# A change to a kernel

A Trainium2 kernel in Tile. Each change is traced through the code before it is run; then its result is given, and at the end why.

## The inputs

From the reference program:

~~~python
D_MODEL = 1024
BATCH = 1
SEQ = 1024
DEPTH = 2
N_MIXERS = 2
N_A_LAYERS = (DEPTH + N_MIXERS - 1) // N_MIXERS
N_B_LAYERS = DEPTH // N_MIXERS
SSM_EXPAND = 2
D_INNER = SSM_EXPAND * D_MODEL
HEAD_DIM = 64
N_HEADS = D_INNER // HEAD_DIM
N_GROUPS = 4
HEADS_PER_GROUP = N_HEADS // N_GROUPS
D_STATE = 128
SSM_CONV = 4
CONV_DIM = D_INNER + 2 * N_GROUPS * D_STATE
D_IN_PROJ = 2 * D_INNER + 2 * N_GROUPS * D_STATE + N_HEADS
CHUNK = 128
DT_MIN = 0.001
DT_MAX = 0.1
CONV_KERNEL = 31
D_FF = -(-8 * D_MODEL // (3 * 256)) * 256
EPS = 1e-5
kernel_name = "hybrid_ssd_conformer_trunk"
_drawn_inputs = setup_inputs
def setup_inputs(seed: int = 0) -> dict:
    key = jax.random.key(seed)
    ks = iter(jax.random.split(key, 40))
    def nrm(shape, scale):
        return jax.random.normal(next(ks), shape, jnp.float32) * scale
    na, nb = N_A_LAYERS, N_B_LAYERS
    x = nrm((BATCH, SEQ, D_MODEL), 1.0)
    u = jax.random.uniform(next(ks), (na, N_HEADS), jnp.float32)
    dt0 = jnp.exp(u * (math.log(DT_MAX) - math.log(DT_MIN)) + math.log(DT_MIN))
    dt0 = jnp.maximum(dt0, 1e-4)
    ssm_dt_bias = dt0 + jnp.log(-jnp.expm1(-dt0))
    ssm_a_log = jnp.log(jax.random.uniform(next(ks), (na, N_HEADS), jnp.float32, 1.0, 16.0))
    return {
        "x": x,
        "ssm_norm": 1.0 + nrm((na, D_MODEL), 0.05),
        "ssm_w_in": nrm((na, D_MODEL, D_IN_PROJ), D_MODEL ** -0.5),
        "ssm_conv_w": nrm((na, SSM_CONV, CONV_DIM), SSM_CONV ** -0.5),
        "ssm_conv_b": nrm((na, CONV_DIM), 0.02),
        "ssm_dt_bias": ssm_dt_bias,
        "ssm_a_log": ssm_a_log,
        "ssm_d": 1.0 + nrm((na, N_HEADS), 0.1),
        "ssm_gate_norm": 1.0 + nrm((na, D_INNER), 0.05),
        "ssm_w_out": nrm((na, D_INNER, D_MODEL), D_INNER ** -0.5),
        "cv_norm": 1.0 + nrm((nb, D_MODEL), 0.05),
        "cv_w_pw1": nrm((nb, D_MODEL, 2 * D_MODEL), D_MODEL ** -0.5),
        "cv_b_pw1": nrm((nb, 2 * D_MODEL), 0.02),
        "cv_dw_w": nrm((nb, CONV_KERNEL, D_MODEL), CONV_KERNEL ** -0.5),
        "cv_dw_b": nrm((nb, D_MODEL), 0.02),
        "cv_ln_g": 1.0 + nrm((nb, D_MODEL), 0.05),
        "cv_ln_b": nrm((nb, D_MODEL), 0.02),
        "cv_w_pw2": nrm((nb, D_MODEL, D_MODEL), D_MODEL ** -0.5),
        "cv_b_pw2": nrm((nb, D_MODEL), 0.02),
        "ffn_norm": 1.0 + nrm((DEPTH, D_MODEL), 0.05),
        "ffn_w_gate": nrm((DEPTH, D_MODEL, D_FF), D_MODEL ** -0.5),
        "ffn_w_up": nrm((DEPTH, D_MODEL, D_FF), D_MODEL ** -0.5),
        "ffn_w_down": nrm((DEPTH, D_FF, D_MODEL), D_FF ** -0.5),
        "final_norm": 1.0 + nrm((D_MODEL,), 0.05),
    }
def setup_inputs(seed=0):
    import zlib
    import numpy as np
    out = dict(_drawn_inputs(seed))
    spreads = {}
    factors = {'cv_norm': 2.73, 'cv_b_pw1': 6.642, 'cv_dw_b': 11.923, 'cv_ln_b': 7.398, 'cv_b_pw2': 4.492}
    for name, (base, spread) in spreads.items():
        noise = np.random.default_rng([zlib.crc32(name.encode()), seed]).standard_normal(out[name].shape)
        drawn = base * np.exp(spread * noise) if base else spread * noise
        out[name] = __import__('jax').numpy.asarray(drawn.astype(out[name].dtype))
    for name, factor in factors.items():
        out[name] = (out[name] * factor).astype(out[name].dtype)
    return out
~~~

## The kernel

This version passes the check below. Parts that the changes do not touch are left out, as marked.

~~~python
from collections import deque
from contextlib import ExitStack
import concourse.bass as bass
import concourse.tile as tile
from concourse import mybir
from concourse.masks import make_identity
F32 = mybir.dt.float32
F32R = mybir.dt.float32r
AF = mybir.ActivationFunctionType
ALU = mybir.AluOpType
AX = mybir.AxisListType
PSUM = bass.MemoryType.PSUM
P = 128
L = 1024
D = 1024
T = 512
KD = D // P
NG = 4
NZ = T // P
DFF = 2816
NF = DFF // P
EPS = 1e-5
_PAR = [("ssm_norm", 8), ("conv_w", 96), ("conv_b", 24), ("gate", 16), ("dskip", 16),
        ("cv_norm", 8), ("b_pw1", 16), ("dw_w", 248), ("dw_b", 8), ("ln_g", 8), ("ln_b", 8),
        ("b_pw2", 8), ("ffn_norm", 16), ("final", 8), ("a_log", 32), ("dt_bias", 1)]
PAR_OFF = {}
# ... lines 27 to 30 left out
PAR_N = _o
NBIG = 17
NHALF = 3
NSMALL = 6
AHEAD = 1
BOOST = 60
NR = 2
HALO = 30
TW = HALO + T
HT = T // 2
MM = 0.2315
MH = 0.119
class Slots:
    def __init__(self, pool, prefix, n, shape):
        self.pool, self.prefix, self.shape = pool, prefix, shape
        self.free = deque(range(n))
        self.own = {}
        self.cnt = 0
    def new(self, name, dt=F32):
        assert self.free, [x[2] for x in self.own.values()]
        i = self.free.popleft()
        self.cnt += 1
        t = self.pool.tile(self.shape, dt, tag=f"{self.prefix}{i}", name=f"{name}_{self.prefix}{self.cnt}")
        self.own[id(t)] = (i, t, name)
        return t
    def drop(self, *ts):
        for t in ts:
            i = self.own.pop(id(t))[0]
            self.free.append(i)
class Unit:
    def __init__(self, run, load=None, t=0.0, pre=()):
        self.run, self.load, self.t, self.pre, self.then = run, load, t, pre, None
def weave(main, fill):
    out, n, m, j = [], len(main), len(fill), 0
    for i, f in enumerate(main):
        out.append(f)
        want = (i + 1) * m // n
        out += fill[j:want]
        j = want
    return out
def put(q, *at):
    out = []
    for i in range(len(q) + 1):
        for k, units in at:
            if (k if k >= 0 else len(q) + k) == i:
                out += units
        out += q[i:i + 1]
    return out
def at(units, places):
    return [(p, units[i:i + 1] if i < len(places) - 1 else units[i:]) for i, p in enumerate(places)]
class Trunk:
    def __init__(self, ctx, tc, io):
        self.tc, self.nc, self.io = tc, tc.nc, io
        self.cp = ctx.enter_context(tc.tile_pool(name="cp", bufs=1))
        self.wp = ctx.enter_context(tc.tile_pool(name="wp", bufs=1))
        self.ps = ctx.enter_context(tc.tile_pool(name="ps", bufs=1, space=PSUM))
        self.banks(mm=(0, 1, 2, 3), ss=(4, 5, 6, 7))
        self.big = Slots(self.cp, "b", NBIG, [P, 4, T])
        self.half = Slots(self.cp, "x", NHALF, [P, 4, HT])
        self.small = Slots(self.cp, "s", NSMALL, [P, T])
        self.n = 0
        self.weng = None
    def nm(self, s):
        self.n += 1
        return f"{s}_{self.n}"
    def banks(self, **use):
        self.use, self.turn = use, dict.fromkeys(use, 0)
    def bank(self, tag):
        if tag not in self.use:
            tag = "all" if "all" in self.use else "mm"
        i = self.use[tag][self.turn[tag] % len(self.use[tag])]
        self.turn[tag] += 1
        return self.ps.tile([P, T], F32, tag=f"p{i}", name=self.nm(f"p{i}"))
    def bank2(self):
        return self.bank("all")
    def consts(self):
        nc, cp = self.nc, self.cp
        self.c_sf, self.c_sr = self.big.new("sf"), self.big.new("sr", F32R)
        ff, fr = (x.rearrange("p a t -> p (a t)") for x in (self.c_sf, self.c_sr))
        self.le, self.cw, self.gh, self.ea = ff[:, :P], ff[:, P:P + 120], ff[:, 256:272], ff[:, 272:304]
        self.dtns = [ff[:, 304 + 128 * i:432 + 128 * i] for i in range(2)]
        self.dtk = ff[:, 560:944].rearrange("p (i c) -> p i c", c=128)
        self.raws = [ff[:, 944 + 516 * i:944 + 516 * i + T + 3] for i in range(2)]
        self.gtr, self.sel = fr[:, :P], fr[:, P:P + 512].rearrange("p (q c) -> p q c", c=64)
        self.er = fr[:, 640:1664].rearrange("p (i t) -> p i t", t=T)
        self.dtr = fr[:, 1664:1920].rearrange("p (i c) -> p i c", c=128)
        self.ndt = self.nraw = 0
        self.par = cp.tile([P, PAR_N], F32, name="par")
        nc.sync.dma_start(self.par, self.io["par"])
        self.ident = cp.tile([P, P], F32, name="ident")
        make_identity(nc, self.ident)
        tmp = self.small.new("fill")
        one, gt = tmp[:, :P], tmp[:, P:2 * P]
        nc.gpsimd.memset(one, 1.0)
        self.onesr = cp.tile([P, P], F32R, name="onesr")
        nc.vector.tensor_copy(self.onesr, one)
        self.ones = self.onesr.bitcast(F32)
        nc.gpsimd.affine_select(out=self.le, in_=one, pattern=[[1, P]], compare_op=ALU.is_ge,
                                fill=0.0, base=0, channel_multiplier=-1)
        nc.gpsimd.affine_select(out=gt, in_=one, pattern=[[-1, P]], compare_op=ALU.is_gt,
                                fill=0.0, base=0, channel_multiplier=1)
        nc.vector.tensor_copy(self.gtr, gt)
        self.small.drop(tmp)
    def selects(self):
        nc = self.nc
        tmp = self.small.new("selo")
        selo = tmp.rearrange("h (q c) -> h q c", c=64)
        nc.gpsimd.memset(selo, 1.0)
        for g in range(NG):
            s = selo[32 * g:32 * g + 8]
            nc.gpsimd.affine_select(out=s, in_=s, pattern=[[1, 8], [0, 64]], compare_op=ALU.is_equal,
                                    fill=0.0, base=0, channel_multiplier=-1)
        nc.vector.tensor_copy(self.sel, selo)
        self.small.drop(tmp)
    def halves(self):
        nc, cp = self.nc, self.cp
        o = PAR_OFF["conv_w"]
        nc.vector.tensor_scalar(self.cw, self.par[:, o:o + 120], 0.5, None, op0=ALU.mult)
        self.spare = cp.tile([P, 1], F32, name="spare")
        self.halo = cp.tile([P, 8, HALO], F32, name="halo")
        o = PAR_OFF["gate"]
        nc.vector.tensor_scalar(self.gh, self.par[:, o:o + 16], 0.5, None, op0=ALU.mult)
    def warm(self, n):
        acc = self.bank("mm")
        for _ in range(n):
            self.nc.tensor.matmul(acc[:, :P], self.ones, self.ones, start=True, stop=True)
    def pcol(self, name, i, n=1):
        o = PAR_OFF[name] + i
        return self.par[:, o:o + n]
    def split(self, hi, lo, src, eng=None):
        self.nc.scalar.activation(hi, src, AF.Copy)
        (eng or self.nc.vector).tensor_tensor(lo, src, hi.bitcast(F32), ALU.subtract)
    def weight(self, src, kk, cols=P, into=None):
        nc = self.nc
        st = self.wp.tile([P, 8, P], F32, tag="wst", bufs=2, name=self.nm("wst"))
        stv = st.rearrange("p k c -> p (k c)")[:, :kk * cols].rearrange("p (k c) -> p k c", c=cols)
        nc.sync.dma_start(stv, src)
        out = []
        for k0 in range(0, kk, 4):
            n = min(4, kk - k0)
            if into is None:
                hi = self.wp.tile([P, 4, P], F32R, tag="whi", bufs=4, name=self.nm("whi"))
                lo = self.wp.tile([P, 4, P], F32R, tag="wlo", bufs=4, name=self.nm("wlo"))
            else:
                hi, lo = (into[:, i + k0 // 4].rearrange("p (k c) -> p k c", c=P) for i in (0, 2))
            self.split(hi[:, :n, :cols], lo[:, :n, :cols], stv[:, k0:k0 + n], self.weng)
            out += [(hi[:, k, :cols], lo[:, k, :cols]) for k in range(n)]
        return out
    def gemm(self, acc, w, rhs):
        n, tot = 0, 3 * len(w)
        for (wh, wl), (xh, xl) in zip(w, rhs):
            for a, b in ((wl, xh), (wh, xl), (wh, xh)):
                self.nc.tensor.matmul(acc, a, b, start=n == 0, stop=n == tot - 1)
                n += 1
    def sq_add(self, key, x, pool=False, add=None):
        nc = self.nc
        w = x.shape[-1]
        def square(to):
            if pool:
                nc.gpsimd.tensor_tensor(to, x, x, ALU.mult)
            else:
                nc.scalar.activation(to, x, AF.Square)
        if key not in self.sums:
            self.sums[key] = self.small.new("ssum")
            square(self.sums[key][:, :w])
            return
        s = self.sums[key][:, :w]
        q = self.small.new("sq")
        square(q[:, :w])
        (add or nc.vector).tensor_tensor(s, s, q[:, :w], ALU.add)
        self.small.drop(q)
    def sqrt_table(self, s):
        self.nc.scalar.activation(self.spare, s[:, :1], AF.Sqrt)
    def rstd_a(self, key, n, tag="ss", nz=NZ):
        nc = self.nc
        s = self.sums.pop(key)
        st = self.bank(tag)
        for z in range(nz):
            nc.tensor.matmul(st[:, z:z + 1], s[:, z * P:(z + 1) * P], self.ones[:, :1], start=True, stop=True)
        self.small.drop(s)
        w = self.cp.tile([P, 16], F32, tag="stat", bufs=3, name=self.nm("stat"))
# ... lines 212 to 218 left out
        rh = self.cp.tile([P, NZ], F32R, tag="rh", bufs=3, name=self.nm("rh"))[:, :nz]
        nc.vector.tensor_copy(rh, r)
        nc.vector.tensor_tensor(t, r, rh.bitcast(F32), ALU.subtract)
        dg = self.small.new("dgh", F32R), self.small.new("dgl", F32R)
        id4 = self.ident.unsqueeze(1).to_broadcast([P, nz, P])
# ... lines 224 to 226 left out
        return dg
    def rstd_b(self, dg, tag="ss", nz=NZ):
        bc = self.bank(tag)[:, :nz * P]
        for k, d in enumerate(dg):
            self.nc.tensor.matmul(bc, self.onesr, d[:, :nz * P], start=k == 0, stop=k == 1)
        self.small.drop(*dg)
        return bc
    def hv(self, b):
        return [self.h[b][d // 4][:, d % 4] for d in range(KD)]
    def norm_u(self, b, gname, g0=0, keep=None, pool=(), whole=False):
        nc = self.nc
        st = {}
        def first():
            st["dg"] = self.rstd_a(("h", b), D)
        def second(d0):
            if d0 == 0:
                st["bc"] = self.rstd_b(st["dg"])
                if keep is not None:
                    nc.scalar.activation(keep, st["bc"], AF.Copy)
                if b in self.UB:
                    self.big.drop(*self.UB.pop(b))
                self.U[b], self.UB[b] = [], []
                if whole:
                    self.RU[b] = [self.big.new("ru"), self.big.new("ru")]
            bigs = self.UB[b]
            for d in range(d0, d0 + 2):
                if d % 4 == 0:
                    bigs += [self.big.new("uhi", F32R), self.big.new("ulo", F32R)]
                hi, lo = bigs[-2][:, d % 4], bigs[-1][:, d % 4]
                t = self.RU[b][d // 4][:, d % 4] if whole else self.small.new("un")
                nc.vector.scalar_tensor_tensor(t, self.hv(b)[d], self.pcol(gname, g0 + d), st["bc"],
                                               op0=ALU.mult, op1=ALU.mult)
                self.split(hi, lo, t, nc.gpsimd if d in pool else None)
                if not whole:
                    self.small.drop(t)
                self.U[b].append((hi, lo))
        return [Unit(first)] + [Unit(lambda d=d: second(d)) for d in range(0, KD, 2)]
# ... lines 264 to 276 left out
    def drop_u(self, b):
        return Unit(lambda: self.big.drop(*self.UB.pop(b)))
    def load_x(self, b):
        for q in range(2):
            t = self.cp.tile([P, 4, T], F32, name=f"h{b}{q}")
            self.h[b].append(t)
            for j in range(4):
                self.nc.sync.dma_start(t[:, j], self.io["xT"][4 * q + j, :, b * T:(b + 1) * T])
    def x_sums(self, b):
        for x in self.hv(b):
            self.sq_add(("h", b), x, True, self.nc.gpsimd)
    def mixer_setup(self):
        nc = self.nc
# ... lines 290 to 297 left out
        self.EM = [self.c_em[:, 0], self.c_em[:, 1], self.c_ms[:, 3]]
        self.EB = self.c_em[:, 2:4].rearrange("p a (j z l) -> p (a j) z l", z=2, l=P)
        self.XDT = [self.c_xd[:, 0], self.c_xd[:, 1]]
        self.XDD = [self.c_xd[:, 2], self.c_xd[:, 3]]
        self.CBM, self.BTOK, self.HT = (self.c_ms[:, i] for i in range(3))
        self.nE = self.nA = 0
        self.carry = self.cp.tile([P, 24, 3], F32, name="carry")
        self.XS, self.SZ, self.YN = {}, {}, {}
    def dt_path(self, b, u=None, fac=None):
        st = {}
        def load():
            st["w"] = self.weight(self.io["w_dt"], 8, 32)
        def gemm():
            st["acc"] = self.bank("mm")
            self.gemm(st["acc"][:32], st["w"], self.U[b] if u is None else u)
        return [Unit(gemm, load), Unit(lambda: self.dt_pre(b, st["acc"], fac)), Unit(lambda: self.dt_post(b))]
    def dt_pre(self, b, acc, fac):
# ... lines 315 to 321 left out
        tp = self.bank("ss")
        for z in range(NZ):
            nc.tensor.transpose(tp[:, z * 32:(z + 1) * 32], raw[:32, z * P:(z + 1) * P], self.ident[:32, :32])
        self.small.drop(raw)
        dt = self.dtn = self.dtns[self.ndt % 2]
        self.ndt += 1
        sa, sb = self.small.new("dta"), self.small.new("dtb")
        v, m, e, t = (sa[:, 128 * i:128 * i + 128] for i in range(4))
        t2, p = (sb[:, 128 * i:128 * i + 128] for i in range(2))
        ts, tt, stt = nc.vector.tensor_scalar, nc.vector.tensor_tensor, nc.vector.scalar_tensor_tensor
        nc.vector.tensor_copy(v, tp[:, :128])
        ts(m, v, 0.0, None, op0=ALU.max)
        stt(e, m, -2.0, v, op0=ALU.mult, op1=ALU.add)
        nc.scalar.activation(e, e, AF.Exp)
        ts(t, e, 2.0, None, op0=ALU.add)
        nc.vector.reciprocal(t, t)
        tt(t, t, e, ALU.mult)
        tt(t2, t, t, ALU.mult)
        ts(p, t2, 1.0 / 15, None, op0=ALU.mult)
        for c in (13, 11, 9, 7, 5, 3):
            stt(p, p, 1.0 / c, t2, op0=ALU.add, op1=ALU.mult)
        stt(p, p, 1.0, t, op0=ALU.add, op1=ALU.mult)
        stt(dt, p, 2.0, m, op0=ALU.mult, op1=ALU.add)
        self.small.drop(sa, sb)
    def dt_post(self, b):
        nc, dt = self.nc, self.dtn
        tt, stt = nc.vector.tensor_tensor, nc.vector.scalar_tensor_tensor
        k, ar, ea = self.dtk, self.dtr, self.ea
        a, dd, et = (k[:, i] for i in range(3))
        nc.scalar.activation(ea, self.pcol("a_log", 0, 32), AF.Exp)
        stt(a.rearrange("p (z h) -> p z h", h=32), dt.rearrange("p (z h) -> p z h", h=32), -1.0,
            ea.unsqueeze(1).to_broadcast([P, NZ, 32]), op0=ALU.mult, op1=ALU.mult)
        nc.scalar.activation(ar[:, 0], a, AF.Copy)
        tt(ar[:, 1], a, ar[:, 0].bitcast(F32), ALU.subtract)
        q = self.bank("ss")
        nc.tensor.matmul(q[:, :128], self.gtr.bitcast(F32), a, start=True, stop=True)
        nc.tensor.matmul(q[:, 128:256], self.ones, a, start=True, stop=True)
        nc.scalar.activation(dd, q[:, :128], AF.Exp)
        tt(dd, dd, dt, ALU.mult)
        nc.scalar.activation(et, q[:, 128:256], AF.Exp)
        z3 = lambda x: x.rearrange("p (z h) -> p z h", h=32)
        self.dt, self.dd, self.et = z3(dt), z3(dd), z3(et)
        ap = self.small.new("apad")
        apz = ap.rearrange("p (z g h) -> p z g h", z=NZ, h=32)
        nc.gpsimd.memset(ap, 0.0)
        nc.gpsimd.tensor_copy(apz[:, :, :, :8], a.rearrange("p (z g h) -> p z g h", z=NZ, h=8))
        ac = self.bank("ss")
        for z in range(NZ):
            nc.tensor.matmul(ac[:, z * P:(z + 1) * P], ap[:, z * P:(z + 1) * P], self.le, start=True, stop=True)
        self.small.drop(ap)
        e = self.small.new("eacs")
        nc.scalar.activation(e, ac, AF.Exp)
        self.split(self.er[:, 0], self.er[:, 1], e)
        self.small.drop(e)
        self.ah, self.al = z3(ar[:, 0].bitcast(F32)), z3(ar[:, 1].bitcast(F32))
    def conv4(self, b, c, acc, dst, fac=None):
        nc = self.nc
        raw = self.raws[self.nraw % 2]
        self.nraw += 1
        if b == 0:
            nc.gpsimd.memset(raw[:, :3], 0.0)
        else:
            nc.gpsimd.tensor_copy(raw[:, :3], self.carry[:, c])
        if fac is None:
            nc.scalar.activation(raw[:, 3:], acc, AF.Copy)
        else:
            nc.vector.tensor_tensor(raw[:, 3:], acc, fac, ALU.mult)
        if b == 0:
            nc.gpsimd.tensor_copy(self.carry[:, c], raw[:, T:])
        v = self.small.new("v")
        w = lambda k: self.cw[:, 4 * c + k:4 * c + k + 1]
        nc.scalar.activation(v, raw[:, 3:], AF.Identity, scale=w(3), bias=self.cw[:, 96 + c:97 + c])
        for k in (2, 1, 0):
            nc.vector.scalar_tensor_tensor(v, raw[:, k:k + T], w(k), v, op0=ALU.mult, op1=ALU.add)
        nc.scalar.activation(dst, v, AF.Tanh)
        nc.vector.scalar_tensor_tensor(dst, dst, 1.0, v, op0=ALU.add, op1=ALU.mult)
        self.small.drop(v)
    def in_proj(self, i, u=None, fac=None):
        b, g = divmod(i, NG)
        par = i % 2
        W = {}
        def load(n):
            W[n] = self.weight(self.io["w_in"][10 * g + n], 8)
        def gemm(n):
            W["acc", n] = self.bank("mm")
            self.gemm(W["acc", n], W.pop(n), self.U[b] if u is None or n >= NR else u)
        def run(n):
            if ("acc", n) not in W:
# ... lines 410 to 413 left out
            elif n < 6:
                if n == 2:
                    self.XS[i] = self.big.new("xs")
                self.conv4(b, 4 * g + n - 2, acc, self.XS[i][:, n - 2], fac if n < NR else None)
            else:
                if n == 6:
                    self.SZ[i] = self.big.new("sz")
                s = self.SZ[i][:, n - 6]
                self.nc.scalar.activation(s, acc, AF.Tanh, scale=0.5)
                self.nc.vector.scalar_tensor_tensor(s, s, 1.0, acc, op0=ALU.add, op1=ALU.mult)
        units = [Unit(lambda n=n: run(n), lambda n=n: load(n)) for n in range(10)]
        if u is not None:
            return [Unit(lambda n=n: gemm(n), lambda n=n: load(n)) for n in range(NR)], [
                Unit(lambda n=n: run(n)) for n in range(NR)] + units[NR:]
        return units
    def ssd(self, i):
        nc = self.nc
        b, g = divmod(i, NG)
        par = i % 2
        BT, CT = self.c_bc[:, par], self.c_bc[:, 2 + par]
        H = self.c_H[:, g]
        zs = lambda z: slice(z * P, (z + 1) * P)
        hs = slice(8 * g, 8 * g + 8)
        st = {}
        tt = nc.vector.tensor_tensor
        r4 = lambda x: x.rearrange("p (j l) -> p j l", l=P)
        r8 = lambda x: x.rearrange("p (h q) -> p h q", q=64)
        head = lambda x, z: x[:, z, hs].unsqueeze(2).to_broadcast([P, 8, 64])
        first = lambda z: b == 0 and z == 0
        last = lambda z: b == 1 and z == NZ - 1
        def prep():
            cb = self.bank("ss")
            for z in range(NZ):
                nc.tensor.matmul(cb[:, zs(z)], BT[:, zs(z)], CT[:, zs(z)], start=True, stop=True)
            tt(r4(self.CBM), r4(cb), self.le.unsqueeze(1).to_broadcast([P, NZ, P]), ALU.mult)
            bt = self.bank("ss")
            for z in range(NZ):
                nc.tensor.transpose(bt[:, zs(z)], BT[:, zs(z)], self.ident)
            nc.scalar.activation(self.BTOK, bt, AF.Copy)
        def A(z):
            for q in range(2):
                amh, aml = self.c_am[:, self.nA % 2], self.c_am[:, 2 + self.nA % 2]
                self.nA += 1
                h4 = slice(8 * g + 4 * q, 8 * g + 4 * q + 4)
                lb = self.le.unsqueeze(1).to_broadcast([P, 4, P])
                nc.gpsimd.tensor_tensor(r4(amh), lb, self.ah[:, z, h4].unsqueeze(2).to_broadcast([P, 4, P]), ALU.mult)
                for k in range(4):
                    h = 8 * g + 4 * q + k
                    nc.scalar.activation(aml[:, zs(k)], self.le, AF.Copy, scale=self.al[:, z, h:h + 1])
                st["am", z, q] = (amh, aml)
            xt = self.bank("ss")
            for j in range(4):
                nc.tensor.transpose(xt[:, zs(j)], self.XS[i][:, j, zs(z)], self.ident)
            tt(r8(self.XDT[z % 2]), r8(xt), head(self.dt, z), ALU.mult)
            if not last(z):
                tt(r8(self.XDD[z % 2]), r8(xt), head(self.dd, z), ALU.mult)
        def B(z):
            for q in range(2):
                amh, aml = st.pop(("am", z, q))
                sg = self.bank("ss")
                nc.tensor.matmul(sg, self.gtr, aml, start=True, stop=False)
                nc.tensor.matmul(sg, self.gtr, amh, start=False, stop=True)
                E = self.EM[self.nE % 3]
                self.nE += 1
                nc.scalar.activation(E, sg, AF.Exp)
                tt(r4(E), r4(E), self.CBM[:, zs(z)].unsqueeze(1).to_broadcast([P, 4, P]), ALU.mult)
                st["m", z, q] = E
        def decay(z):
            w = slice(z * P, (z + 2) * P)
            for a in range(2):
                eb = self.bank("ss")
                for j in range(2):
                    gp = slice(32 * g, 32 * g + 8)
                    lt = self.sel.rearrange("p q c -> p (q c)")[gp, zs(2 * a + j)]
                    o = eb[:, 2 * P * j:2 * P * (j + 1)]
                    nc.tensor.matmul(o, lt, self.er[gp, 1, w], start=True, stop=False)
                    nc.tensor.matmul(o, lt, self.er[gp, 0, w], start=False, stop=True)
                nc.scalar.activation(self.c_em[:, 2 + a], eb, AF.Copy)
        def C(z):
            XS, SZ = self.XS[i], self.SZ[i]
            EB = self.EB[:, :, z % 2]
            if not first(z):
                O = self.bank("ss")
                for j in range(4):
                    nc.tensor.matmul(O[:, zs(j)], H[:, zs(j)], CT[:, zs(z)], start=True, stop=True)
                tt(EB, EB, r4(O), ALU.mult)
            Y = self.bank("ss")
            for q in range(2):
                E = st.pop(("m", z, q))
                for r in range(4):
                    hh = 4 * q + r
                    po = 64 * (hh % 2)
                    nc.tensor.matmul(Y[po:po + 64, zs(hh // 2)], self.XDT[z % 2][:, hh * 64:(hh + 1) * 64],
                                     E[:, zs(r)], start=True, stop=True)
            if not last(z):
                S = self.bank("ss")
                nc.tensor.matmul(S, self.BTOK[:, zs(z)], self.XDD[z % 2], start=True, stop=True)
                if first(z):
                    nc.scalar.activation(H, S, AF.Copy)
                else:
                    nc.gpsimd.tensor_tensor(r8(self.HT), r8(H), head(self.et, z), ALU.mult)
                    tt(H, self.HT, S, ALU.add)
            if not first(z):
                tt(EB, EB, r4(Y), ALU.add)
            for j in range(4):
                src = Y[:, zs(j)] if first(z) else EB[:, j]
                nc.vector.scalar_tensor_tensor(EB[:, j], XS[:, j, zs(z)], self.pcol("dskip", 4 * g + j), src,
                                               op0=ALU.mult, op1=ALU.add)
            tt(SZ[:, :, zs(z)], SZ[:, :, zs(z)], EB, ALU.mult)
            if z == 0:
                self.sums["g", i] = self.small.new("gsum")
            sq = self.small.new("gsq")
            nc.scalar.activation(r4(sq), SZ[:, :, zs(z)], AF.Square, scale=0.5)
            nc.vector.tensor_reduce(self.sums["g", i][:, zs(z)], sq.rearrange("p (j l) -> p l j", l=P),
                                    axis=AX.X, op=ALU.add)
            self.small.drop(sq)
        def t1():
            self.big.drop(self.XS.pop(i))
            st["dg"] = self.rstd_a(("g", i), 512)
        def t2():
            SZ = self.SZ.pop(i)
            bc = self.rstd_b(st["dg"])
            yh, yl = self.big.new("yh", F32R), self.big.new("yl", F32R)
            for j in range(4):
                nc.vector.scalar_tensor_tensor(SZ[:, j], SZ[:, j], self.gh[:, 4 * g + j:4 * g + j + 1], bc,
                                               op0=ALU.mult, op1=ALU.mult)
                self.split(yh[:, j], yl[:, j], SZ[:, j])
            self.big.drop(SZ)
            self.YN[i] = (yh, yl)
        steps = [prep, lambda: A(0), lambda: (B(0), decay(0)), lambda: A(1)]
        for z in range(NZ):
            steps.append(lambda z=z: (C(z), decay(2)) if z == 1 else C(z))
            if z + 1 < NZ:
                steps.append(lambda z=z: B(z + 1))
            if z + 2 < NZ:
                steps.append(lambda z=z: A(z + 2))
        return [Unit(f) for f in steps + [t1, t2]]
    def w_out(self, i):
        b, g = divmod(i, NG)
        W = {}
        def load(d):
            W[d] = self.weight(self.io["w_out"][8 * g + d], 4)
        def run(d):
            yh, yl = self.YN[i]
            acc = self.bank("mm")
            self.gemm(acc, W.pop(d), [(yh[:, j], yl[:, j]) for j in range(4)])
            h = self.hv(b)[d]
            self.nc.vector.tensor_tensor(h, h, acc, ALU.add)
            if g == NG - 1:
                self.sq_add(("h", b), h)
            if d == KD - 1:
                self.big.drop(yh, yl)
        return [Unit(lambda d=d: run(d), lambda d=d: load(d)) for d in range(KD)]
    def sums_u(self, b):
        nc = self.nc
        tt, stt = nc.vector.tensor_tensor, nc.vector.scalar_tensor_tensor
        lo, hi = slice(HT, T), slice(0, HT)
        f32 = lambda x: x.bitcast(F32)
        def join(q):
            if q == 0:
                self.RU[b] = [self.big.new("ru"), self.big.new("ru")]
            h, l = self.UB[b][2 * q:2 * q + 2]
            for j in (slice(0, 2), slice(2, 4)):
                tt(self.RU[b][q][:, j], f32(h[:, j]), f32(l[:, j]), ALU.add)
        def keep(name, x):
            t = self.big.new("tu", F32R)
            v = t.rearrange("p a (x y) -> p (a x) y", y=HT)
            self.split(v[:, :4], v[:, 4:], x)
            self.TU[b][name] = [(v[:, k], v[:, 4 + k]) for k in range(4)]
            self.TB[b].append(t)
        def first():
            r0, r1 = self.RU[b]
            self.TU[b], self.TB[b] = {}, []
            tt(r0[:, :, lo], r0[:, :, lo], r0[:, :, hi], ALU.subtract)
            tt(r0[:, :, hi], r0[:, :, hi], r1[:, :, hi], ALU.subtract)
            stt(r1[:, :, hi], r0[:, :, lo], -1.0, r1[:, :, hi], op0=ALU.mult, op1=ALU.subtract)
            keep("t2", r1[:, :, hi])
        def second():
            r0, r1 = self.RU[b]
            keep("n3", r0[:, :, hi])
            tt(r1[:, :, lo], r1[:, :, lo], r1[:, :, hi], ALU.add)
            keep("t4", r1[:, :, lo])
            self.big.drop(r1)
        def last():
            r0, (uh, ul) = self.RU.pop(b)[0], self.UB[b][:2]
            self.split(uh[:, :, hi], ul[:, :, hi], r0[:, :, lo])
            self.big.drop(r0)
            for name, k0, c in (("b11", 0, lo), ("t1", 0, hi), ("b21", 4, lo), ("b22", 4, hi)):
                self.TU[b][name] = [(h[:, c], l[:, c]) for h, l in self.U[b][k0:k0 + 4]]
        return [Unit(lambda q=q: join(q)) for q in range(2) if b not in self.whole] + [
            Unit(first), Unit(second), Unit(last)]
    def seven(self, b, src, done):
        nc = self.nc
        W, A = {}, {}
        tt, add, sub = nc.vector.tensor_tensor, ALU.add, ALU.subtract
        def fetch():
            W["q"] = self.big.new("wq")
            nc.sync.dma_start(W["q"], src.rearrange("p a k c -> p a (k c)"))
        def sums():
            q, s = W["q"], self.big.new("ws")
            W["s"] = s
            tt(s[:, 1:3], q[:, 0:4:3], q[:, 2:3].to_broadcast([P, 2, T]), add)
            tt(s[:, 0], q[:, 0], s[:, 2], add)
            tt(s[:, 3], q[:, 1], s[:, 0], add)
        def pair(n0, n1, x, last):
            w = self.big.new("wh", F32R)
            self.split(w[:, 0:2], w[:, 2:4], x)
            for i, n in enumerate((n0, n1)):
                W[n] = [tuple(w[:, i + o, k * P:(k + 1) * P] for o in (0, 2)) for k in range(4)]
            W["big", last] = w
        def wa():
            pair("a11", "a12", W["q"][:, 0:2], "a12")
        def wb():
            pair("s2", "s3", W["s"][:, 0:2], "s3")
            hi = self.wp.tile([P, 4, P], F32R, tag="whi", bufs=4, name=self.nm("whi"))
            lo = self.wp.tile([P, 4, P], F32R, tag="wlo", bufs=4, name=self.nm("wlo"))
            flat = lambda x: x.rearrange("p k c -> p (k c)")
            self.split(flat(hi), flat(lo), W["q"][:, 3])
            W["a22"] = [(hi[:, k], lo[:, k]) for k in range(4)]
            self.big.drop(W.pop("q"))
        def wc():
            pair("s1", "s4", W["s"][:, 2:4], "s4")
            self.big.drop(W.pop("s"))
        def product(wn, un, to, more=False):
            n = 0
            for (wh, wl), (xh, xl) in zip(W.pop(wn), self.TU[b][un]):
                for x, y in ((wl, xh), (wh, xl), (wh, xh)):
                    nc.tensor.matmul(to, x, y, start=n == 0 and not more, stop=n == 11, skip_group_check=True)
                    n += 1
            if ("big", wn) in W:
                self.big.drop(W.pop(("big", wn)))
        def p1():
            a, c = self.bank("gs"), self.bank("gs")
            A["a"], A["e"], A["c"] = a[:, :HT], c[:, :HT], c[:, HT:]
            product("a11", "b11", A["a"])
            A["s"] = self.small.new("vw")
            A["v"], A["u"] = A["s"][:, :HT], A["s"][:, HT:]
            nc.scalar.activation(A["v"], A["a"], AF.Copy)
        def p2():
            product("a12", "b21", A["e"])
            A["x"] = self.half.new("hx")
            tt(A["x"][:, 1], A["v"], A["e"], add)
        def p6():
            product("s2", "t2", A["a"], True)
            nc.scalar.activation(A["u"], A["a"], AF.Copy)
        def p7():
            product("s3", "n3", A["c"])
        def p5():
            product("s1", "t1", A["a"], True)
            nc.scalar.activation(A["v"], A["a"], AF.Copy)
            tt(A["x"][:, 2], A["c"], A["v"], sub)
        def p3():
            product("s4", "b22", A["a"], True)
            done(A["a"], (A["x"],))
        def p4():
            product("a22", "t4", A["c"], True)
            tt(A["x"][:, 3], A["c"], A["u"], sub)
            self.small.drop(A.pop("s"))
            done(None, (A["x"],))
        t = 12 * MH
        return {1: Unit(p1, t=t, pre=((12, fetch), (4.5, wa))), 2: Unit(p2, t=t),
                6: Unit(p6, t=t, pre=((9, sums), (4.5, wb))), 7: Unit(p7, t=t),
                5: Unit(p5, t=t, pre=((4.5, wc),)), 3: Unit(p3, t=t), 4: Unit(p4, t=t)}
    def ffn(self, l, f0, nf, blocks, done=(), halves=False, fast=False):
        nc = self.nc
        hid, W = {b: [] for b in blocks}, {}
        def hl(b, f):
            t = hid[b][f // 2]
            return t[:, f % 2], t[:, 2 + f % 2]
        def load_gu(f, s):
            p, m = divmod(f0 + f, 2)
            W[f, s] = self.weight(self.io["w_gu"][l, p, s, :, 2 * m:2 * m + 2].rearrange("p a k c -> p (a k) c"), 8)
# ... lines 686 to 700 left out
        def gate(f, quarter, rest):
            x = W["x", f] = rest[0]
            if quarter is not None:
                nc.scalar.activation(x[:, 0], quarter, AF.Silu)
            else:
                nc.scalar.activation(x[:, 1:], x[:, 1:], AF.Silu)
        def up(f, quarter, rest):
            b, y = blocks[0], rest[0]
            x = W["x", f]
            if quarter is not None:
                nc.vector.tensor_tensor(x[:, 0], x[:, 0], quarter, ALU.mult)
                return
            nc.vector.tensor_tensor(x[:, 1:], x[:, 1:], y[:, 1:], ALU.mult)
            t = self.big.new("hid", F32R)
            hid[b].append(t)
            self.split(t[:, 0:2], t[:, 2:4], x.rearrange("p (m n) c -> p m (n c)", n=2))
            self.half.drop(W.pop(("x", f)), y)
        def load_dn(d):
            keep = self.big.new("wdn", F32R) if halves else None
            W["d", d] = self.weight(self.io["w_dn"][l, d, :, f0:f0 + nf], nf, into=keep)
        def dn(d, c, part):
            w = W["d", d]
            if d == 1 and done:
# ... lines 724 to 742 left out
    def chain(self, *parts):
        out = list(parts[0][0])
        for (_, dn), nxt in zip(parts, parts[1:] + (None,)):
            out += nxt[0][:2] + dn + nxt[0][2:] if nxt else dn
        return out
    def chain7(self, *parts, free, hold, lag=4, gap=2):
        first, parts = (parts[:1], parts[1:]) if not isinstance(parts[0][0][0], dict) else ((), parts)
# ... lines 750 to 780 left out
    def cin(self, j):
        return self.ci[j // 3].rearrange("p a t -> p (a t)")[:, j % 3 * TW:(j % 3 + 1) * TW]
    def pw1(self, b):
        nc = self.nc
        W = {}
        def load(j, s):
            W[j, s] = self.weight(self.io["w_pw1"][j, :, s], 8)
# ... lines 788 to 833 left out
    def cnorm(self, b):
# ... lines 835 to 837 left out
        def total():
            s = st["s"] = self.small.new("msum")
            c = cs()
            nc.vector.tensor_tensor(s, c[0], c[1], ALU.add)
            for x in c[2:]:
                nc.vector.tensor_tensor(s, s, x, ALU.add)
        def center(j0):
            if j0 == 0:
                st["mu"] = self.bank2()
                nc.tensor.matmul(st["mu"], self.ones, st["s"], start=True, stop=True)
                self.small.drop(st["s"])
            for c in cs()[j0:j0 + 4]:
                nc.vector.scalar_tensor_tensor(c, st["mu"], -1.0 / D, c, op0=ALU.mult, op1=ALU.add)
                self.sq_add(("c", b), c)
        def first():
            st["dg"] = self.rstd_a(("c", b), D)
        def second(j0):
# ... lines 855 to 858 left out
            for j in range(j0, j0 + 2):
# ... lines 860 to 862 left out
                nc.vector.tensor_tensor(c, c, st["bc"], ALU.mult)
                nc.scalar.activation(c, c, AF.Silu, scale=self.pcol("ln_g", j), bias=self.pcol("ln_b", j))
                hi, lo = bigs[-2][:, j % 4], bigs[-1][:, j % 4]
                self.split(hi, lo, c)
                self.LU[b].append((hi, lo))
                if j % 4 == 3:
                    self.big.drop(self.co[b][j // 4])
        return ([Unit(total)] + [Unit(lambda j=j: center(j)) for j in (0, 4)] + [Unit(first)]
                + [Unit(lambda j=j: second(j)) for j in range(0, 8, 2)])
    def pw2(self, b):
        nc = self.nc
        W = {}
        def load(d):
            W[d] = self.weight(self.io["w_pw2"][d], 8)
        def run(d):
            acc = self.bank2()
            self.gemm(acc, W.pop(d), self.LU[b])
            h = self.hv(b)[d]
            nc.vector.scalar_tensor_tensor(h, acc, self.pcol("b_pw2", d), h, op0=ALU.add, op1=ALU.add)
            self.sq_add(("h", b), h)
            if d == KD - 1:
                self.big.drop(*self.LB[b])
        return [Unit(lambda d=d: run(d), lambda d=d: load(d), 24 * MM) for d in range(KD)]
    def final(self, b, part=()):
        nc = self.nc
        st = {}
        n = T // 2 if part else T
        t0 = part[0] if part else 0
        def first():
            st["dg"] = self.rstd_a(("h", b) + part, D, nz=n // P)
        def second():
            bc = self.rstd_b(st["dg"], nz=n // P)
            for d in range(KD):
                h = self.hv(b)[d][:, t0:t0 + n]
                nc.vector.scalar_tensor_tensor(h, h, self.pcol("final", d), bc, op0=ALU.mult, op1=ALU.mult)
                nc.sync.dma_start(self.io["yT"][d, :, b * T + t0:b * T + t0 + n], h)
        return [Unit(first), Unit(second)]
    def run(self):
        nc = self.nc
        self.h = {0: [], 1: []}
        self.U, self.UB, self.TU, self.TB, self.RU, self.sums, self.LU, self.LB = ({} for _ in range(8))
        self.whole = set()
        self.ci, self.co = [], {0: [], 1: []}
        call = lambda f, *a: Unit(lambda: f(*a))
        self.consts()
        self.mixer_setup()
        fac = self.small.new("fac")
        raw = []
        dt = self.dt_path(0, raw, fac)
        early, ip = self.in_proj(0, raw, fac)
        dt[0].load()
        self.load_x(0)
        self.warm(10)
        early[0].load()
        u, rb = self.raw_u(0, "ssm_norm")
        self.halves()
        raw += u
        nu = self.norm_u(0, "ssm_norm", 0, fac, (0, 1, 3, 5, 7))
        dt[0].load = early[0].load = None
        q = dt[:1] + nu + early + [call(lambda: self.big.drop(*rb))] + dt[1:] + [call(self.selects)] + ip[:NR]
        q += [call(lambda: self.small.drop(fac))] + ip[NR:]
        q += [call(self.load_x, 1)]
        for i in range(8):
            wo = self.w_out(i - 1) if i else []
            post = []
            if i == 3:
                dtp = self.dt_path(1)
                ip = self.in_proj(4)
                n1 = self.norm_u(1, "ssm_norm")
                fill = [self.drop_u(0)] + put(wo, *at(n1, (0, 2, 3, 4, 6))) + dtp[:1] + ip[:1] + dtp[1:2] + ip[1:]
                post = dtp[2:]
            elif i < 7:
                ip = self.in_proj(i + 1)
                fill = ([call(self.x_sums, 1)] if i == 2 else []) + ip[:3] + wo + ip[3:]
            else:
                ag, ad = self.ffn(0, 18, 4, [0])
                fill = [self.drop_u(1)] + put(wo, *at(self.norm_u(0, "ffn_norm"), (2, 4, 5, 6, 8))) + ag[:6]
            q += weave(self.ssd(i), fill) + post
        q += [Unit(lambda: self.big.drop(*self.mix_bigs)), call(self.phase, 8)]
        fast = lambda *a, **k: self.ffn(*a, fast=True, **k)
        su = self.sums_u(0)
        q += ag[6:] + put(weave(self.w_out(7), ad), *at(su, (1, 3, 5, 8, 16)))
        n1 = self.norm_u(1, "ffn_norm")
        c = self.chain7(fast(0, 0, 6, [0]), fast(0, 6, 6, [0]), fast(0, 12, 4, [0]), fast(0, 16, 2, [0], [0]), free=0, hold=5)
        q += [call(self.phase7)] + put(c, *at(n1, (-11, -9, -7, -5, -3))) + [call(self.phase, 8)]
        n0 = self.norm_u(0, "cv_norm")
        p1, cv = self.pw1(0), self.conv31(0, 1000)
        c = self.chain(self.ffn(0, 8, 7, [1]), self.ffn(0, 15, 7, [1]))
        q += put(c[:2], *at(n0, (0, 1))) + [call(self.phase, 6, nc.gpsimd)]
        for j in range(8):
            q += p1[2 * j:2 * j + 2] + (cv[j:j + 1] if j < 4 else [])
        ln, p2 = self.cnorm(0), self.pw2(0)
        q += cv[4:] + put(c[2:], *at(ln, (-10, -9, -8, -6, -4, -3, -2, -1)))
        q += [call(self.phase, 8)]
        q += put(p2, *at(self.sums_u(1), (2, 3, 4, 5, 6)))
        n0 = self.norm_u(0, "ffn_norm", 8)
        c = self.chain7(fast(0, 0, 6, [1]), fast(0, 6, 2, [1], [1]), free=1, hold=6)
        q += [call(self.phase7)] + put(c, *at(n0, (-13, -11, -9, -7, -5))) + [call(self.phase, 8)]
        n1 = self.norm_u(1, "cv_norm")
        p1, cv = self.pw1(1), self.conv31(1, 1200)
        c = self.chain(self.ffn(1, 0, 7, [0]), self.ffn(1, 7, 7, [0]))
        q += put(c[:2], *at(n1, (0, 1))) + [call(self.phase, 6, nc.gpsimd)]
        for j in range(8):
            q += p1[2 * j:2 * j + 2] + (cv[j:j + 1] if j < 4 else [])
        ln, p2 = self.cnorm(1), self.pw2(1)
        q += cv[4:] + put(c[2:], *at(ln, (-10, -9, -8, -6, -4, -3, -2, -1)))
        q += [call(self.phase, 8)]
        self.whole = {1}
        q += put(p2, *at(self.sums_u(0), (2, 3, 4, 5, 6)))
        n1 = self.norm_u(1, "ffn_norm", 8, whole=True)
        c = self.chain7(fast(1, 14, 6, [0]), fast(1, 20, 2, [0], [0]), free=0, hold=5)
        q += [call(self.phase7)] + put(c, *at(n1, (-13, -11, -9, -7, -5)))
        f0, f1, f2 = self.final(0), self.final(1, (0,)), self.final(1, (HT,))
        c = self.chain7(self.ffn(1, 0, 2, [1]), fast(1, 2, 6, [1]), fast(1, 8, 6, [1]), fast(1, 14, 4, [1]),
                        fast(1, 18, 4, [1], [1], True), free=1, hold=4)
        q += put(c, *at(self.sums_u(1), (1, 2, 4)), (2, f0[:1]), (3, f0[1:]), (-7, f1[:1]), (-5, f1[1:])) + f2
        self.emit(q)
    def phase7(self):
        self.banks(gs=(0, 1, 2, 3), ss=(4,), all=(5, 6, 7))
        self.weng = None
    def phase(self, n, weng=None):
        self.banks(all=tuple(range(n)), cv=tuple(range(n, 8)))
        self.weng = weng
    def emit(self, q):
        loads = [k for k, u in enumerate(q) if u.load]
        done = 0
        begin, early = 0.0, []
        for k, u in enumerate(q):
            early += [(begin - lead, fn) for lead, fn in u.pre]
            u.begin = begin
            begin += u.t
        early.sort(key=lambda x: x[0])
        def ahead(fn):
            keep = self.tc.cur_priority
            self.tc.cur_priority = keep - BOOST
            fn()
            self.tc.cur_priority = keep + (self.tc.cur_priority - keep + BOOST)
        for k, u in enumerate(q):
            while early and early[0][0] <= u.begin + 1e-6:
                ahead(early.pop(0)[1])
            while done < len(loads) and (loads[done] <= k or (sum(1 for x in loads[:done] if x >= k) < 1 + AHEAD
# ... lines 1004 to 1009 left out
def build(nc, tc, io):
    with ExitStack() as ctx:
        Trunk(ctx, tc, io).run()
def layout(inputs):
# ... lines 1014 to 1016 left out
    def tiles(w, k):
        return w.reshape(k, P, -1, P).transpose(2, 1, 0, 3)
    pieces = {
# ... lines 1020 to 1034 left out
        "dt_bias": np.tile(f["ssm_dt_bias"][0], 4).reshape(P, 1),
# ... lines 1036 to 1054 left out
def kernel(**inputs):
# ... lines 1056 to 1060 left out
    for name, a in arrays.items():
        io[name] = nc.dram_tensor(name, a.shape, mybir.dt.from_np(a.dtype), kind="ExternalInput").ap()
    io["yT"] = nc.dram_tensor("yT", (KD, P, L), F32, kind="ExternalOutput").ap()
# ... lines 1064 to 1068 left out
~~~

## The check

Each version is built for the chip and then run in the instruction-level simulator with its race detector on. The run must end, and the outputs must be finite and agree with the reference within bounds. A version can fail by a data race, a semaphore race, a deadlock, NaN or inf, wrong values, a read of memory that it has not written, or a refusal by the build. The simulator fills memory that was never written with NaN and refuses most reads of bytes that still belong to an earlier tile. Tile gives a tile its slot at its first write; tiles of one tag take their slots in the order in which the code first writes them, while other ready work may be reordered; a deadlock over slots is found when the kernel is built.

## Change 1, to the kernel above

~~~diff
--- before.py
+++ after.py
@@ -112,8 +112,9 @@
         self.dtk = ff[:, 560:944].rearrange("p (i c) -> p i c", c=128)
         self.raws = [ff[:, 944 + 516 * i:944 + 516 * i + T + 3] for i in range(2)]
         self.gtr, self.sel = fr[:, :P], fr[:, P:P + 512].rearrange("p (q c) -> p q c", c=64)
-        self.er = fr[:, 640:1664].rearrange("p (i t) -> p i t", t=T)
-        self.dtr = fr[:, 1664:1920].rearrange("p (i c) -> p i c", c=128)
+        self.er = fr[:, 640:1152]
+        self.dtr = fr[:, 1152:1408].rearrange("p (i c) -> p i c", c=128)
+        self.part = ff[:, 1976:1978]
         self.ndt = self.nraw = 0
         self.par = cp.tile([P, PAR_N], F32, name="par")
         nc.sync.dma_start(self.par, self.io["par"])
@@ -133,15 +134,21 @@
         self.small.drop(tmp)
     def selects(self):
         nc = self.nc
-        tmp = self.small.new("selo")
-        selo = tmp.rearrange("h (q c) -> h q c", c=64)
-        nc.gpsimd.memset(selo, 1.0)
-        for g in range(NG):
-            s = selo[32 * g:32 * g + 8]
-            nc.gpsimd.affine_select(out=s, in_=s, pattern=[[1, 8], [0, 64]], compare_op=ALU.is_equal,
-                                    fill=0.0, base=0, channel_multiplier=-1)
-        nc.vector.tensor_copy(self.sel, selo)
-        self.small.drop(tmp)
+        tmp = [self.small.new("selo"), self.small.new("selp")]
+        nc.gpsimd.memset(self.part, 1.0)
+        for k, t in enumerate(tmp):
+            selo = t.rearrange("h (q c) -> h q c", c=64)
+            nc.gpsimd.memset(t, 1.0)
+            for g in range(NG):
+                s = selo[32 * g:32 * g + 16]
+                nc.gpsimd.affine_select(out=s, in_=s, pattern=[[1, 8], [0, 64]], compare_op=ALU.is_equal,
+                                        fill=0.0, base=8 * k, channel_multiplier=-1)
+                m = self.part[32 * g:32 * g + 16, k:k + 1]
+                nc.gpsimd.affine_select(out=m, in_=m, pattern=[[0, 1]], compare_op=ALU.is_ge,
+                                        fill=0.0, base=-8 * k + 7 * (1 - k), channel_multiplier=2 * k - 1)
+        nc.vector.tensor_tensor(self.sel, tmp[0].rearrange("h (q c) -> h q c", c=64),
+                                tmp[1].rearrange("h (q c) -> h q c", c=64), ALU.add)
+        self.small.drop(*tmp)
     def halves(self):
         nc, cp = self.nc, self.cp
         o = PAR_OFF["conv_w"]
@@ -364,15 +371,20 @@
         ap = self.small.new("apad")
         apz = ap.rearrange("p (z g h) -> p z g h", z=NZ, h=32)
         nc.gpsimd.memset(ap, 0.0)
-        nc.gpsimd.tensor_copy(apz[:, :, :, :8], a.rearrange("p (z g h) -> p z g h", z=NZ, h=8))
+        for k in range(2):
+            nc.gpsimd.tensor_copy(apz[:, :, :, 8 * k:8 * k + 8], a.rearrange("p (z g h) -> p z g h", z=NZ, h=8))
         ac = self.bank("ss")
         for z in range(NZ):
             nc.tensor.matmul(ac[:, z * P:(z + 1) * P], ap[:, z * P:(z + 1) * P], self.le, start=True, stop=True)
         self.small.drop(ap)
         e = self.small.new("eacs")
         nc.scalar.activation(e, ac, AF.Exp)
-        self.split(self.er[:, 0], self.er[:, 1], e)
-        self.small.drop(e)
+        x = self.small.new("ehi", F32R)
+        nc.scalar.activation(x, e, AF.Copy)
+        tt(e, e, x.bitcast(F32), ALU.subtract)
+        nc.vector.tensor_scalar(e, e, self.part[:, 1:2], None, op0=ALU.mult)
+        stt(self.er, x.bitcast(F32), self.part[:, 0:1], e, op0=ALU.mult, op1=ALU.add)
+        self.small.drop(e, x)
         self.ah, self.al = z3(ar[:, 0].bitcast(F32)), z3(ar[:, 1].bitcast(F32))
     def conv4(self, b, c, acc, dst, fac=None):
         nc = self.nc
@@ -464,6 +476,9 @@
             xt = self.bank("ss")
             for j in range(4):
                 nc.tensor.transpose(xt[:, zs(j)], self.XS[i][:, j, zs(z)], self.ident)
+            for j in range(4):
+                x = self.XS[i][:, j, zs(z)]
+                nc.scalar.activation(x, x, AF.Copy, scale=self.pcol("dskip", 4 * g + j))
             tt(r8(self.XDT[z % 2]), r8(xt), head(self.dt, z), ALU.mult)
             if not last(z):
                 tt(r8(self.XDD[z % 2]), r8(xt), head(self.dd, z), ALU.mult)
@@ -483,11 +498,9 @@
             for a in range(2):
                 eb = self.bank("ss")
                 for j in range(2):
-                    gp = slice(32 * g, 32 * g + 8)
+                    gp = slice(32 * g, 32 * g + 16)
                     lt = self.sel.rearrange("p q c -> p (q c)")[gp, zs(2 * a + j)]
-                    o = eb[:, 2 * P * j:2 * P * (j + 1)]
-                    nc.tensor.matmul(o, lt, self.er[gp, 1, w], start=True, stop=False)
-                    nc.tensor.matmul(o, lt, self.er[gp, 0, w], start=False, stop=True)
+                    nc.tensor.matmul(eb[:, 2 * P * j:2 * P * (j + 1)], lt, self.er[gp, w], start=True, stop=True)
                 nc.scalar.activation(self.c_em[:, 2 + a], eb, AF.Copy)
         def C(z):
             XS, SZ = self.XS[i], self.SZ[i]
@@ -515,17 +528,14 @@
                     tt(H, self.HT, S, ALU.add)
             if not first(z):
                 tt(EB, EB, r4(Y), ALU.add)
-            for j in range(4):
-                src = Y[:, zs(j)] if first(z) else EB[:, j]
-                nc.vector.scalar_tensor_tensor(EB[:, j], XS[:, j, zs(z)], self.pcol("dskip", 4 * g + j), src,
-                                               op0=ALU.mult, op1=ALU.add)
+            tt(EB, r4(Y) if first(z) else EB, XS[:, :, zs(z)], ALU.add)
             tt(SZ[:, :, zs(z)], SZ[:, :, zs(z)], EB, ALU.mult)
             if z == 0:
                 self.sums["g", i] = self.small.new("gsum")
             sq = self.small.new("gsq")
             nc.scalar.activation(r4(sq), SZ[:, :, zs(z)], AF.Square, scale=0.5)
-            nc.vector.tensor_reduce(self.sums["g", i][:, zs(z)], sq.rearrange("p (j l) -> p l j", l=P),
-                                    axis=AX.X, op=ALU.add)
+            tt(sq[:, :2 * P], sq[:, :2 * P], sq[:, 2 * P:], ALU.add)
+            tt(self.sums["g", i][:, zs(z)], sq[:, :P], sq[:, P:2 * P], ALU.add)
             self.small.drop(sq)
         def t1():
             self.big.drop(self.XS.pop(i))
~~~

### Trace

1. The diff in order.
 - `consts`: `self.er` shrinks from `fr[:, 640:1664]` viewed as two rows to `fr[:, 640:1152]`; `self.dtr` moves to `fr[:, 1152:1408]`; new `self.part = ff[:, 1976:1978]` in the tile `c_sf`.
 - `selects`: two small tiles instead of one, 16 partitions per group, masks written into `self.part`, `self.sel` is the sum.
 - `dt_post`: `ap` gets two copies of `a` per group; a new small `ehi`; `self.er` is formed with `self.part`.
 - `A(z)`: four ScalarE activations scale `XS` in place by `dskip`.
 - `decay`: one matmul of 16 contraction rows instead of two of 8.
 - `C(z)`: one add of `XS` instead of four fused operations; the `tensor_reduce` becomes two adds.

2. Layout. A big tile is [P, 4, 512], or 2048 fp32 columns. In `fr`: `gtr` 0..127, `sel` 128..639, `er` 640..1151 (512 columns), `dtr` 1152..1407. Nothing overlaps. In `ff`: `raws[0]` is 944..1458, `raws[1]` is 1460..1974, `part` is 1976..1977. All lie below 2048, and `part` shares no column with another view.

3. Selector values. With `pattern=[[1, 8], [0, 64]]` and multiplier -1, the tested value is base + q - p.
 - k = 0, base 0: kept where p = q, so p 0..7; rows 8..15 become 0.
 - k = 1, base 8: kept where p = q + 8, so rows 8..15.
 - The sum has a 1 in column q at rows q and q + 8. Rows 16..31 hold 2.0, but `gp = slice(32 * g, 32 * g + 16)` never reads them. This closes.

4. Mask values. For k = 0 the base is 0 + 7 and the multiplier -1: 7 - p >= 0 keeps p 0..7. For k = 1 the base is -8 and the multiplier 1: p - 8 >= 0 keeps p 8..15. Column 0 is the high mask and column 1 the low mask, as `dt_post` needs. Each 16-row slice starts at 32g; the memset and the selects on it stay on the same partitions.

5. Small slots. In `selects`, `fac` plus two tiles gives 3 of 6. In `dt_post`, `ap` is dropped before `e`, then `x` joins: `fac`, `e`, `x` is 3 of 6. For block 1, `dt_post` runs in `post`, after all units of `ssd(3)` and its fill, so `gsum` has been dropped by `rstd_a`. No assertion is met there.

6. Algebra of `er`. On rows 0..7 it is x * 1 + (e - x) * 0, the high part. On rows 8..15 it is x * 0 + (e - x) * 1, the low part. The duplicate in `apz[:, :, :, 8:16]` makes `ac` rows 8..15 of each group equal rows 0..7. The contraction over 16 rows then gives high plus low. This is right provided that `self.part` is filled when read.

7. Who fills `self.part` before its first read? The only writers are in `selects`: `nc.gpsimd.memset(self.part, 1.0)` and the affine selects on `m`. The readers are in `dt_post`: `nc.vector.tensor_scalar(e, e, self.part[:, 1:2], ...)` and `stt(self.er, x.bitcast(F32), self.part[:, 0:1], e, ...)`. The order in `run` is `q = dt[:1] + nu + early + [...] + dt[1:] + [call(self.selects)] + ip[:NR]`. `dt_path` returns three units: the gemm, `dt_pre`, `dt_post`. So `dt[1:]` is `dt_pre` then `dt_post`, and `selects` stands after both.

8. Can something else turn that order round? `selects` is a plain `Unit` with no `load` and no `pre`, so the printed mechanisms that move work forward, `ahead` over `u.pre` and the loads, do not touch it. Part of `emit` is left out, but it walks `enumerate(q)` in order. Tile derives dependencies from the order in which accesses are recorded: the read in `dt_post` is recorded first, the memset later, so the memset becomes a write after a read and must wait for it. The scheduler therefore keeps the read before the write on every schedule.

9. Could the two columns hold something by then? `consts` writes `self.le` in `c_sf`; `halves` writes `cw` and `gh`; `dt_pre` writes `dtns`; `dt_post` writes `ea` and `dtk`. `conv4` writes `raws` up to 1974, and later in any case. `c_sf` takes the first big slot, so there is no earlier tile. None of the printed writers covers columns 1976 and 1977, and `mixer_setup`, partly left out, has no printed use of `part`. The bytes are unwritten at the read.

10. Was this order harmless before? Yes: `selects` used to write only `sel`, first read in `decay`, which belongs to `ssd(0)` and follows the projections. The new `part` has a reader earlier than that, so the old place no longer serves. For the read itself, the scalar operand of both VectorE instructions comes from NaN-filled bytes; if let through, all of `er` for block 0 becomes NaN and reaches `decay`.

11. `A(z)`: the four transposes read `XS[i][:, j, zs(z)]` before the in-place scale in code order, so `xt` holds the unscaled values for `XDT` and `XDD`. Each z is scaled once, z = 0..3, and `C(z)` follows `A(z)`. `dskip` is a [P, 1] fp32 scale, legal for ACTIVATE. Closed.

12. `C(z)`: for `first(z)`, `tt(EB, r4(Y), XS, ADD)` has one PSUM input, which the Trainium skill's PSUM page permits (at most one tensor input for VectorE). Otherwise `EB` is its own input and output elementwise. The squares add columns 0..255 with 256..511, then 0..127 with 128..255: the four j blocks, the same sum as before.

13. `decay`: 16 rows starting at partition 32g, output `[P, 256]`, two column ranges of one bank, each `start=True, stop=True`. The second start clears bits, not data, and nothing accumulates after it. Closed.

14. Weighing. The layout, masks, matmuls and in-place scale hold. One fault is certain on every schedule: block 0's `dt_post` reads `self.part` before `selects` writes it. It is met early, as a read of never-written SBUF, with NaN in the decay factors as its consequence. The forecast is a failure by a read of unwritten memory.

Verdict before the run: it reads memory that it has not written, or goes out of bounds (chance of passing: 3 in 100).

### Result

The version read memory that it had not written, or went out of bounds.

~~~text
RuntimeError: Attempt to read data for sbuf tensor sf_b1_64 (id: 6) accessed memory that's uninitialized
~~~

## Trying a fix

Step 7 found this fault. The message's `sf_b1_64` is the `c_sf` tile, first of the big tiles (`b1`), whose columns 1976 and 1977 are `self.part`; it prints no column. `selects` must be recorded before block 0's `dt_post`, its first reader.

~~~diff
--- before.py
+++ after.py
@@ -930,5 +930,5 @@
         nu = self.norm_u(0, "ssm_norm", 0, fac, (0, 1, 3, 5, 7))
         dt[0].load = early[0].load = None
-        q = dt[:1] + nu + early + [call(lambda: self.big.drop(*rb))] + dt[1:] + [call(self.selects)] + ip[:NR]
+        q = dt[:1] + nu + early + [call(lambda: self.big.drop(*rb)), call(self.selects)] + dt[1:] + ip[:NR]
         q += [call(lambda: self.small.drop(fac))] + ip[NR:]
         q += [call(self.load_x, 1)]
~~~

The memset and the selects on `self.part` are now recorded before both reads, so Tile makes the reads wait. `selects` holds `fac` and two small tiles, 3 of 6, drops its two before `dt_pre`, and takes no PSUM bank while the early projections hold theirs. `sel` is still ready before `decay`. What remains is a second fault hidden in `decay`, `A` or `C`, which the trace closed, or in left-out lines; passing is likely. Chance of passing: 89 in 100.

The patched version passed the check.

The run confirms that the reordering cures the fault and that no second fault hides behind it in the simulator; the patched version was not run on a chip. The order added includes what `dt_post` needs from `self.part`, and the work for `sel`, which could wait until `decay`, moves forward with it. All of the change is kept. The printed code shows no other place to mend.

## Why change 1 failed

The deciding rule, that bytes never written may as a rule not be read, comes from the message and the stated check; that the write comes too late follows from the code. Before the change, `selects` filled only `sel`, first read in `decay`. On a chip (not run) the failing order would scale the high and low parts by whatever SBUF held, so `er` and the block 0 decay factors would be wrong unless those bytes happened to hold the masks: harm, by the code.

The trace in hindsight. The forecast was right and rests on the real cause. Step 7 decided it by setting the queue order beside the writers and the two readers of `self.part`; step 9 excluded other printed writers of columns 1976 and 1977, and step 8 the printed ways of moving a unit forward.

Steps 8 and 9 rested partly on left-out lines of `emit` and `mixer_setup`; the result settles that nothing there fills the columns in time. The patched version keeps the new layout, masks, 16-row matmuls and in-place scaling, so those closures hold in the simulator.

To carry over. When a change lets an existing setup function also fill a new buffer, find the first reader of that buffer in the work queue and check that the setup unit stands before it; the old position was only proven for the old output.
